# A change to a kernel

A Trainium2 kernel in raw Bass. Each change is traced through the code before it is run; then its result is given, and at the end why.

## The inputs

From the reference program:

~~~python
D_MODEL = 1024
BATCH = 1
SEQ = 512
DEPTH = 2
N_MIXERS = 2
NORM_EPS = 1e-6
MLA_HEADS = 8
MLA_Q_LORA = 384
MLA_KV_LORA = 256
MLA_NOPE = 128
MLA_ROPE = 64
MLA_V = 128
ROPE_THETA = 10000.0
ATTN_QBLOCK = 128
HG_HEADS = 8
HG_DK = D_MODEL // HG_HEADS
HG_DV = D_MODEL // HG_HEADS
HG_CHUNK = 64
PEER_HEADS = 8
PEER_NKEYS = 128
PEER_EXPERTS = PEER_NKEYS * PEER_NKEYS
PEER_QDIM = 256
PEER_HALF = PEER_QDIM // 2
PEER_TOPK = 16
PEER_TBLOCK = 128
kernel_name = 'hybrid_mla_hgrn2_peer'
_drawn_inputs = setup_inputs
def setup_inputs(seed: int = 0) -> dict:
    key = jax.random.key(seed)
    ks = jax.random.split(key, 20)
    n_a = (DEPTH + N_MIXERS - 1) // N_MIXERS
    n_b = DEPTH // N_MIXERS
    F = HG_HEADS * HG_DK
    E = HG_HEADS * HG_DV
    def nrm(k, shape, scale):
        return jax.random.normal(k, shape, jnp.float32) * scale
    def gain(k, shape):
        return 1.0 + 0.02 * jax.random.normal(k, shape, jnp.float32)
    return {
        'x': nrm(ks[0], (BATCH, SEQ, D_MODEL), 1.0),
        'positions': jnp.broadcast_to(jnp.arange(SEQ, dtype=jnp.int32), (BATCH, SEQ)),
        'ln_mix': gain(ks[1], (DEPTH, D_MODEL)),
        'ln_ffn': gain(ks[2], (DEPTH, D_MODEL)),
        'ln_final': gain(ks[3], (D_MODEL,)),
        'mla_w_in': nrm(ks[4], (n_a, D_MODEL, MLA_Q_LORA + MLA_KV_LORA + MLA_ROPE), D_MODEL ** -0.5),
        'mla_q_norm': gain(ks[5], (n_a, MLA_Q_LORA)),
        'mla_w_q_up': nrm(ks[6], (n_a, MLA_Q_LORA, MLA_HEADS * (MLA_NOPE + MLA_ROPE)), MLA_Q_LORA ** -0.5),
        'mla_kv_norm': gain(ks[7], (n_a, MLA_KV_LORA)),
        'mla_w_kv_up': nrm(ks[8], (n_a, MLA_KV_LORA, MLA_HEADS * (MLA_NOPE + MLA_V)), MLA_KV_LORA ** -0.5),
        'mla_w_out': nrm(ks[9], (n_a, MLA_HEADS * MLA_V, D_MODEL), (MLA_HEADS * MLA_V) ** -0.5),
        'hg_w_in': nrm(ks[10], (n_b, D_MODEL, 2 * F + 2 * E), D_MODEL ** -0.5),
        'hg_lb': nrm(ks[11], (DEPTH, F), 0.5),
        'hg_out_norm': gain(ks[12], (n_b, E)),
        'hg_w_out': nrm(ks[13], (n_b, E, D_MODEL), E ** -0.5),
        'peer_w_q': nrm(ks[14], (DEPTH, D_MODEL, PEER_HEADS * PEER_QDIM), D_MODEL ** -0.5),
        'peer_sub_keys': nrm(ks[15], (DEPTH, PEER_HEADS, 2, PEER_NKEYS, PEER_HALF), PEER_HALF ** -0.5),
        'peer_u': nrm(ks[16], (DEPTH, PEER_EXPERTS, D_MODEL), D_MODEL ** -0.5),
        'peer_v': nrm(ks[17], (DEPTH, PEER_EXPERTS, D_MODEL), (PEER_HEADS * PEER_TOPK) ** -0.5),
    }
def setup_inputs(seed=0):
    import zlib
    import numpy as np
    out = dict(_drawn_inputs(seed))
    spreads = {}
    factors = {'ln_mix': 3.158,
     'ln_ffn': 41.147,
     'ln_final': 9.027,
     'mla_q_norm': 8.0,
     'mla_kv_norm': 8.0,
     'hg_out_norm': 18.052}
    for name, (base, spread) in spreads.items():
        noise = np.random.default_rng([zlib.crc32(name.encode()), seed]).standard_normal(out[name].shape)
        drawn = base * np.exp(spread * noise) if base else spread * noise
        out[name] = __import__('jax').numpy.asarray(drawn.astype(out[name].dtype))
    for name, factor in factors.items():
        out[name] = (out[name] * factor).astype(out[name].dtype)
    return out
~~~

## The kernel

This version passes the check below. Parts that the changes do not touch are left out, as marked.

~~~python
from contextlib import ExitStack
import numpy as np
import concourse.bass as bass
from concourse import mybir
ALU = mybir.AluOpType
ACT = mybir.ActivationFunctionType
AX = mybir.AxisListType
F32 = mybir.dt.float32
F32R = mybir.dt.float32r
BF16 = mybir.dt.bfloat16
F16 = mybir.dt.float16
I32 = mybir.dt.int32
U32 = mybir.dt.uint32
P = 128
SEQ, DM = 512, 1024
# ... lines 16 to 20 left out
QC, VC = Q_LORA // P, KV_LORA // P
# ... lines 22 to 29 left out
LEVELS = 7
# ... lines 31 to 38 left out
RING = 4
# ... lines 40 to 58 left out
STREAM = [("z", 6), ("q_up", 5), ("k_up", 2), ("v_up", 2), ("mla_out", 8),
          ("pq0", 16), ("u0", NKEYS), ("v0", NKEYS),
          ("hg_q", 8), ("hg_f", 8), ("hg_i", 8), ("hg_g", 8), ("hg_out", 8),
          ("pq1", 16), ("u1", NKEYS), ("v1", NKEYS)]
BASE, N_TILES = {}, 0
for _name, _n in STREAM:
    BASE[_name] = N_TILES
# ... lines 66 to 69 left out
G_AT, G_COLS = {}, 0
for _name, _n in G_NAMES:
    G_AT[_name] = G_COLS
    G_COLS += _n
ARENA = 26304
M_SAME, M_LEVEL = SEQ, SEQ + P
M_IOTA = M_LEVEL + LEVELS * SEQ // 2
M_PAIR, M_COLS = M_IOTA + P, M_IOTA + P + 2 * TOPK
TIME = [*range(SEQ // 2), *range(SEQ - P - 1, SEQ // 2 - 1, -1), *range(SEQ - 1, SEQ - P - 1, -1)]
GATE_UNIT = 4096.0
def steps_before(tile, count, first, end):
    return count * min(max(tile - first, 0), end - first) // (end - first)
def quads_before(tile):
    return 4 * steps_before(tile, QUADS // 4, FIRST_QUAD, END_QUAD)
def group_at(group):
    return next(tile for tile in range(NKEYS) if quads_before(tile + 1) > 4 * group)
def octets_at(step):
    first = [FIRST_QUAD] + [group_at(g) + 1 for g in range(QUADS // 4 - 1)]
    return [2 * g + b for g, at in enumerate(first) for b in range(2) if step == at + b]
def dots_before(tile):
    first = FIRST_DVE_LOW - RING + 1
    return HK * min(max(tile - first, 0), NKEYS - first) // (NKEYS - first)
# ... lines 92 to 97 stand in the diff
def act_loads_before(step):
    return min(max(min(2 * (step - NKEYS + 3), ACTS_EARLY), step - NKEYS, 0), NKEYS)
def lows_before(n):
    return sum(not low_by_dve(k) for k in range(n)), sum(low_by_dve(k) for k in range(n))
class Banks:
    def __init__(self):
        self.bank, self.before, self.ready, self.frees = {}, {}, {}, {}
        self.signals = 0
        self.count = {"act": 0, "dve": 0, "exp": 0, "state": 0, "kd": 0, "sum": 0, "turn": 0, "gate": 0}
        self.turn, self.last, self.under = {}, {}, {}
    def add(self, key, frees, tile=None, banks=tuple(range(8))):
        n = self.turn.get(banks, 0)
        self.turn[banks] = n + 1
        bank = self.bank[key] = banks[n % len(banks)]
        self.before[key] = self.last.get(bank)
        self.last[bank] = key
        if tile is None:
            self.signals += 1
            self.ready[key] = ("ps_ready", self.signals)
        else:
            self.ready[key] = ("tile_used", tile + 1)
        self.count[frees] += 1
# ... lines 120 to 130 left out
def recurrence():
# ... lines 132 to 135 left out
    for n in range(8 * HEADS + 2):
        h, p = divmod(n, 8)
# ... lines 138 to 158 left out
def plan():
# ... lines 160 to 207 left out
    for n in range(8):
        b.add(("hg_q", n), "act", BASE["hg_q"] + n)
# ... lines 210 to 212 left out
    for what, h, p in recurrence():
        if what == "a":
            b.add(("a", h, p), "dve", None, (0, 1))
        elif what == "gate":
            if p == 0:
                b.add(("hg_g", h), "gate", BASE["hg_g"] + h, (6,))
        elif what not in ("values", "project"):
            b.add((what, h), *{"turn": ("turn", None, (4,)), "kd": ("kd", None, (4,)), "st": ("state", None, (5,)),
                               "ho": ("act", None, (7,))}[what])
    eight("hg_out", BASE["hg_out"] + 7, "dve", (0, 1, 2, 3, 6, 7, 5, 4))
    peer(1)
    return b
def model(nc, x, pos, consts, masks, gains, fgain, frows, mla_t, hg_t, pq_t, keys_t, u_t, u_rows, v_t, out):
    jobs = plan()
    ctx = ExitStack()
    with ctx:
# ... lines 229 to 231 left out
        def sem(name):
            if name not in sems:
                sems[name] = ctx.enter_context(nc.semaphore(name))
            return sems[name]
# ... lines 236 to 238 left out
        w_raw = sb("w_raw", [P, RING, 1024])
        w_hi = sb("w_hi", [P, RING, 1024], F32R)
        w_lo = sb("w_lo", [P, RING, 1024], F32R)
# ... lines 242 to 259 left out
        def f32(ap):
            return ap.bitcast(F32)
# ... lines 262 to 309 left out
        gk, gq, gb, gg_, gv = (cut(4096 * n, HEADS, SEQ) for n in range(5))
# ... lines 311 to 313 left out
        def level_keys(ap, m):
            return of_halves(ap, 0, SEQ // 2 + m, 2 * m, P // m, 1, m)
        def level_queries(ap, m):
            return of_halves(ap, m, SEQ // 2, 2 * m, P // m, 1, m)
# ... lines 318 to 333 left out
        hi_ready, pool_low, dve_low = sem("hi_ready"), sem("pool_low"), sem("dve_low")
# ... lines 335 to 351 left out
        def ready(eng, key):
            name, count = jobs.ready[key]
            eng.wait_ge(sem(name), count)
        def free(ins, key):
            return ins.then_inc(freed[jobs.frees[key][0]], 1)
        def was_freed(eng, key):
            frees, count = jobs.frees[key]
            eng.wait_ge(freed[frees], count)
        def wait_low(eng, n):
            by_pool, by_dve = lows_before(n)
            if low_by_dve(n):
                eng.wait_ge(dve_low, by_dve + 1)
            else:
                eng.wait_ge(pool_low, by_pool + 1)
        def row_landed(eng, layer, k):
            per_layer = len(range(k % ROWS, 2 * HK, ROWS))
            eng.wait_ge(row_in[k % ROWS], 16 * (per_layer * layer + k // ROWS + 1))
        def row_consumed(eng, layer, k):
            if k < HK:
                eng.wait_ge(sem("dotted"), HK * layer + k + 1)
            else:
                eng.wait_ge(sem("far_added"), HK * layer + k - HK + 1)
# ... lines 374 to 383 stand in the diff
        u_at, v_at = u_rows, v_t.rearrange("l c p d -> (l c p) d")
        blocks = {
            "z": mla_t, "pq0": pq_t[0], "u0": u_t[0], "v0": v_t[0], "hg_q": hg_t, "pq1": pq_t[1],
            "u1": u_t[1], "v1": v_t[1],
        }
        block = ctx.enter_context(nc.Block())
        @block.sync
        def _(sp):
            def load_tile(n, src, slot):
                if n >= RING:
                    wait_low(sp, n - RING)
                sp.dma_start(w_raw[:, slot, :], src).then_inc(landed[slot], 16)
            def load_range(name, count, first=0):
                tiles = blocks[name]
                for k in range(first, first + count):
                    load_tile(BASE[name] + k, tiles[k], (BASE[name] + k) % RING)
            for t in range(TT):
                sp.dma_start(resid[:, t, :], x[t * P:(t + 1) * P, :]).then_inc(x_in[t], 16)
            sp.dma_start(gain[:, :], gains).then_inc(sem("gain_in"), 16)
            load_range("z", 2)
            sp.dma_start(const[:, P:C_COLS], consts[:, P:C_COLS]).then_inc(sem("const_in"), 16)
# ... lines 405 to 407 left out
            def experts(layer):
# ... lines 409 to 411 left out
                was_freed(sp, ("mla_out", 7) if layer == 0 else ("hg_out", 7))
# ... lines 413 to 432 left out
                for s in range(2 * NKEYS + 8):
                    if s < NKEYS:
                        load_tile(bu + s, u[s], (bu + s) % RING)
                    elif s < 2 * NKEYS:
# ... lines 437 to 450 left out
            load_range("hg_q", 40)
# ... lines 452 to 461 left out
        def _(pool):
            def lows(first, end):
                for n in range(first, end):
                    pool.wait_ge(hi_ready, n + 1)
                    pool.tensor_tensor(w_lo[:, n % RING, :], w_raw[:, n % RING, :], f32(w_hi[:, n % RING, :]),
                                       ALU.subtract).then_inc(pool_low, 1)
            def gather(layer, first, end):
                for k in range(first, end):
                    if k >= ROWS:
                        row_consumed(pool, layer, k - ROWS)
                    elif layer:
                        row_consumed(pool, layer - 1, 2 * HK - 1)
                    at = row_at[:, k % HK:k % HK + 1]
                    pool.indirect_dma_start(row[k % ROWS], None, u_at if k < HK else v_at,
                                            bass.IndirectOffsetOnAxis(ap=at, axis=0))\
                        .then_inc(row_in[k % ROWS], 16)
            def gathers(layer):
                bu = BASE[f"u{layer}"]
                pool.wait_ge(sem("row_at"), layer + 1)
                pool.wait_ge(sem("far_scaled"), layer + 1)
                gather(layer, 0, EARLY_ROWS)
                lows(bu + FIRST_GATHER, bu + FIRST_DVE_LOW)
# ... lines 484 to 490 stand in the diff
                half, b = SEQ // 2, gb[:, h, :]
                if k == 0:
                    ins = pool.tensor_tensor(of_halves(d, 0, half, P, 2, 1, P),
                                             of_halves(b, P - 1, half, P, 2, 0, P),
                                             of_halves(b, 0, half, P, 2, 1, P), ALU.subtract)
                else:
                    m = P >> k
                    ins = pool.tensor_tensor(of_halves(d, 0, half, 2 * m, P // m, 1, 2 * m),
                                             of_halves(b, 0, half, 2 * m, P // m, 1, 2 * m),
                                             of_halves(b, m - 1, half + m, 2 * m, P // m, 0, 2 * m), ALU.subtract)
                ins.then_inc(sem("level_diff"), 1)
            lows(0, BASE["u0"] + FIRST_GATHER)
            gathers(0)
            lows(BASE["hg_q"], BASE["hg_g"] + 2)
            def head_roots(h):
                pool.wait_ge(sem("head_sq"), h + 1)
                pool.tensor_scalar(rstd[:, h, :], head_sum[:, h, :], P * EPS, None, ALU.add)\
                    .then_inc(sem("head_mean"), 1)
                pool.wait_ge(sem("head_mean"), h + 1)
                pool.tensor_tensor(rstd[:, h, :], rstd[:, h, :], minus_half, ALU.pow).then_inc(sem("head_rstd"), 1)
# ... lines 511 to 524 stand in the diff
            gathers(1)
        @block.scalar
        def _(act):
            step = [0]
            def chain(ins):
                step[0] += 1
                ins.then_inc(sem("act_step"), 1)
                act.wait_ge(sem("act_step"), step[0])
            def high(n, slot, lap):
                act.wait_ge(landed[slot], lap * 16 + 16)
                if n >= RING:
                    act.wait_ge(tile_used, n - (RING - 1))
                act.activation(w_hi[:, slot, :], w_raw[:, slot, :], ACT.Copy).then_inc(hi_ready, 1)
            def next_high(n):
                if n + RING < N_TILES:
                    high(n + RING, n % RING, (n + RING) // RING)
            def square_of_resid(k, i):
                t = tile_order(k)[i]
                if k >= 1:
                    act.wait_ge(sem("resid_done"), TT * (k - 1) + i + 1)
                else:
                    act.wait_ge(x_in[t], 16)
# ... lines 547 to 662 left out
            def experts(layer):
# ... lines 664 to 682 left out
                def gelu(c):
# ... lines 684 to 686 left out
                    elif layer:
# ... lines 688 to 737 left out
            for n in range(8):
                ready(act, ("hg_q", n))
                free(act.activation(gq[:, n, :], PSb(("hg_q", n)), ACT.Silu), ("hg_q", n))
                next_high(BASE["hg_q"] + n)
            for n in range(8):
                ready(act, ("hg_f", n))
                ins = free(act.activation(gb[:, n, :], PSb(("hg_f", n)), ACT.Sigmoid), ("hg_f", n))
                next_high(BASE["hg_f"] + n)
            for h in range(HEADS):
                act.wait_ge(sem("forget"), h + 1)
                if h >= 2:
                    act.wait_ge(sem("cumulated"), h - 1)
                act.activation(diff[:, h % 2, :], gb[:, h, :], ACT.Ln).then_inc(sem("forget_log"), 1)
                if h % 2:
                    next_high(BASE["hg_i"] + h // 2)
            next_high(BASE["hg_i"] + 4)
            next_high(BASE["hg_i"] + 5)
            def gate_tanh(h):
                ready(act, ("hg_g", h))
                act.activation(gg_[:, h, :], PSb(("hg_g", h)), ACT.Tanh, scale=0.5).then_inc(sem("gate_tanh"), 1)
            def values_out(n):
                ready(act, ("hg_i", n))
                free(act.activation(vrec[:, n // 2, (n % 2) * 512:(n % 2) * 512 + 512],
                                    PSb(("hg_i", n)), ACT.Copy), ("hg_i", n))
            def decay(h):
                act.wait_ge(sem("cumulated"), h + 1)
                if h >= 2:
                    was_freed(act, ("st", h - 2))
# ... lines 766 to 772 stand in the diff
                if k == 0:
                    act.activation(scaling(n), d, ACT.Exp).then_inc(sem("level_exp"), 1)
                    return
                m = P >> k
                by_part = scaling(n).rearrange("p (w s b m) -> p w s b m", w=2, s=2, m=m)
                act.activation(by_part[:, 0], level_keys(d, m), ACT.Exp, scale=-1.0)
                act.activation(by_part[:, 1], level_queries(d, m), ACT.Exp).then_inc(sem("level_exp"), 1)
            def head_squares(h):
                ready(act, ("ho", h))
                for c in range(TT):
                    t = slice(c * P, (c + 1) * P)
                    ins = act.activation(gk[:, h, t], PSb(("ho", h))[:, t], ACT.Square,
                                         accum_out=head_sum[:, h, c:c + 1])
                ins.then_inc(sem("head_sq"), 1)
            def head_scaled(h):
                act.wait_ge(sem("head_rstd"), h + 1)
                for c in range(TT):
                    t = slice(c * P, (c + 1) * P)
                    ins = act.activation(gq[:, h, t], PSb(("ho", h))[:, t], ACT.Copy, scale=rstd[:, h, c:c + 1])
                free(ins, ("ho", h))
            def gated_high(h):
                act.wait_ge(sem("gated"), h + 1)
                if h < 3:
                    act.wait_ge(sem("gate_room"), h + 1)
                act.activation(x_hi[:, h, :], gq[:, h, :], ACT.Copy).then_inc(sem("gated_high"), 1)
            for n in range(2):
                values_out(n)
            was_freed(act, ("hg_i", 1))
            decay(0)
            for n in range(2):
                level_exp(n)
            for n in range(2, 8):
                values_out(n)
            for h in range(HEADS):
# ... lines 807 to 814 stand in the diff
                             ("kd", h))
                        if h < HEADS - 1:
                            next_high(BASE["hg_g"] + h)
                    if k == 6 and h >= 1:
                        head_squares(h - 1)
                    if k == 1 and h >= 2:
                        head_scaled(h - 2)
                    if (h, k) in ((0, 2), (0, 3)):
                        next_high(BASE["hg_i"] + 4 + k)
                    if gate_finished(8 * h + k) is not None:
                        gate_tanh(gate_finished(8 * h + k))
                    if (h, k) in ((7, 0), (7, 2), (7, 4)):
                        gated_high(k // 2)
            gate_tanh(HEADS - 1)
            head_scaled(HEADS - 2)
            gated_high(3)
            gated_high(4)
            next_high(BASE["hg_g"] + HEADS - 1)
            gated_high(5)
            head_squares(HEADS - 1)
            gated_high(6)
            head_scaled(HEADS - 1)
            gated_high(7)
            for n in range(8 - APART):
                next_high(BASE["hg_out"] + n)
# ... lines 840 to 851 left out
        def _(dve):
            step = [0]
            def chain(ins):
                step[0] += 1
                ins.then_inc(sem("dve_step"), 1)
                dve.wait_ge(sem("dve_step"), step[0])
# ... lines 858 to 869 left out
                t = tile_order(k)[i]
                reciprocal_root(k, i)
                dve.tensor_scalar(scaled[:, t, :], resid[:, t, :], stat[:, t:t + 1], None, ALU.mult)\
                   .then_inc(sem("scaled"), 1)
            def norm(k, name=None, scale=scale_rows):
                for i in range(TT + 1):
                    if i == 1 and k in (2, 4):
                        scale(k, 0)
                    if i < TT and (i or k not in (2, 4)):
                        if name is not None:
                            add_to_resid(name, tile_order(k)[i])
                        if i >= 2 or i == 1 and k not in (2, 4):
                            scale(k, i - 1)
                        mean_square(k, i)
                    if i == TT:
                        scale(k, i - 1)
                if scale is not scale_rows:
                    return
                for c in range(KC):
                    g = G_AT[["mix0", "ffn0", "mix1", "ffn1"][k]] + c
                    dve.wait_ge(sem("x_high"), KC * k + c + 1)
# ... lines 891 to 896 stand in the diff
                    ready(dve, (name, n))
                    free(dve.tensor_tensor(part, part, PSb((name, n)), ALU.add), (name, n))
                was_freed(dve, (name, 2 * t + 1))
                dve.sem_inc(sem("resid_done"), 1)
            dve.memset(stat[:, 12:13], 1.0).then_inc(sem("one_made"), 1)
            dve.memset(kr[0][ROPE:P], 0.0)
            dve.memset(kr[1][0:ROPE], 0.0)
            norm(0)
            dve.wait_ge(sem("pos_in"), 16)
            dve.wait_ge(sem("const_in"), 16)
            angle, turns = tmp[:, 2, :], tmp[:, 3, :]
            dve.tensor_copy(turns, posi).then_inc(sem("pos_read"), 1)
            dve.wait_ge(sem("pos_read"), 1)
            chain(dve.tensor_scalar(angle, turns, const[:, C_INV:C_INV + 1], None, ALU.mult))
            def whole_turns(n):
                chain(dve.tensor_scalar(turns, angle, INV_2PI, 0.25 * n, ALU.mult, ALU.add))
                chain(dve.tensor_scalar(turns, turns, ROUNDER, None, ALU.add))
                chain(dve.tensor_scalar(turns, turns, ROUNDER, None, ALU.subtract))
            def within_turn(n):
                r = tmp[:, n, :]
                chain(dve.scalar_tensor_tensor(r, turns, -TWO_PI[0], angle, ALU.mult, ALU.add))
# ... lines 918 to 961 left out
            def latent_lows(ms):
                for m in ms:
                    dve.wait_ge(sem("latent_high"), m + 1)
                    dve.tensor_tensor(x_lo[:, m, :], zT[:, m, :], f32(x_hi[:, m, :]), ALU.subtract)\
                       .then_inc(sem("latent_low"), 1)
            queries, values = range(QC), range(QC, QC + VC)
            whole_turns(0)
            within_turn(0)
            sum_of_squares(queries)
            whole_turns(1)
            latent_mean(0)
            scale_latents(0, queries)
            sum_of_squares(values)
            latent_lows(queries)
# ... lines 976 to 1000 left out
            dve.tensor_tensor(lbt[:, 0:2, :], both, wide(lbt[:, 2, :], [P, 2, KC], 1), ALU.subtract)\
# ... lines 1002 to 1012 left out
            for n in range(4 * HEADS):
# ... lines 1014 to 1017 left out
                if n >= 6 and (n - 6) % 4 == 0:
                    h = (n - 6) // 4
                    dve.wait_ge(sem("o_high"), h + 1)
                    free(dve.tensor_tensor(x_lo[:, h, :], PSb(("o", h)), f32(x_hi[:, h, :]), ALU.subtract),
# ... lines 1022 to 1024 left out
            free(dve.tensor_tensor(x_lo[:, h, :], PSb(("o", h)), f32(x_hi[:, h, :]), ALU.subtract), ("o", h))
# ... lines 1026 to 1030 left out
            chain(dve.tensor_tensor(lbt[:, 1, :], lbt[:, 1, :], lbt[:, 0, :], ALU.subtract))
# ... lines 1032 to 1044 left out
            def route(layer, t):
# ... lines 1046 to 1075 left out
                dve.tensor_tensor(top[:, t], top[:, t], wide(gsum[:, 0:HEADS], [P, HEADS, TOPK], 2),
                                  ALU.subtract).then_inc(sem("top_less_max"), 1)
            def experts(layer):
                bu, bv = BASE[f"u{layer}"], BASE[f"v{layer}"]
                norm(2 * layer + 1, "mla_out" if layer == 0 else "hg_out")
# ... lines 1081 to 1103 left out
                def routes():
                    def twice(bank):
                        return wide(PS[:, bank, 0:D], [P, D, 2], 2)
                    dve.wait_ge(sem("routeT_ps"), 3 * layer + 2)
                    dve.tensor_copy(routeT[:, 0], twice(5))
                    chain(dve.tensor_copy(routeT[:, 1], twice(4)))
                    dve.wait_ge(sem("routeT_ps"), 3 * layer + 3)
                    chain(dve.tensor_scalar(routeT[:, 2], twice(6), GATE_UNIT, None, ALU.mult))
                    dve.scalar_tensor_tensor(routeT[:, 3], twice(6), GATE_UNIT, routeT[:, 2],
                                             ALU.mult, ALU.subtract).then_inc(sem("routeT"), 1)
                    dve.wait_ge(sem("routeT"), layer + 1)
                def make_onehots(o):
                    if o >= 2:
                        dve.wait_ge(gates_made, 4 + QUADS * layer + 2 * (o - 1))
                    full = [P, 8, P // 2, 2]
                    index = wide(iota_pairs, full, 1)
                    def slots(n):
                        return wide(routeT[:, n, 8 * o:8 * o + 8], full, 2)
                    def pairs(ap):
                        return ap.rearrange("p t (e w) -> p t e w", w=2)
                    if o or layer:
                        dve.wait_ge(onehots, QUADS // 2 * layer + o)
                    dve.tensor_tensor(pairs(onehot1[:, o % 2]), index, slots(0), ALU.is_equal)
                    chain(dve.tensor_tensor(pairs(same2), index, slots(1), ALU.is_equal))
# ... lines 1128 to 1137 stand in the diff
                    dve.scalar_tensor_tensor(r, r, 1.0, far_x, ALU.mult, ALU.mult,
                                             accum_out=far_act[:, k:k + 1]).then_inc(sem("dotted"), 1)
                def far_weights(b):
                    part = slice(b * HK // 4, (b + 1) * HK // 4)
                    dve.wait_ge(sem("far_gelu"), 4 * layer + b + 1)
                    chain(dve.tensor_tensor(far_w[:, part], far_gelu[:, part],
                                            top[:, FAR].rearrange("p h k -> p (h k)")[:, part], ALU.mult))
                def far_add(k):
                    row_landed(dve, layer, HK + k)
                    r = row[(HK + k) % ROWS]
                    if k:
                        dve.wait_ge(sem("far_added"), HK * layer + k)
                    dve.scalar_tensor_tensor(resid[:, FAR, :], r, far_w[:, k:k + 1], resid[:, FAR, :],
                                             ALU.mult, ALU.add).then_inc(sem("far_added"), 1)
                def make_product(c):
                    g = c // GF
                    dve.wait_ge(act_loaded[c % RING], 16 * (NKEYS // RING * layer + c // RING + 1))
                    if c % GF == 0:
                        dve.wait_ge(gate_loaded[g % 2], 16 * (GG // 2 * layer + g // 2 + 1))
                    if c >= RING:
                        dve.wait_ge(sem("product_low"), NKEYS * layer + c - RING + 1)
# ... lines 1159 to 1162 left out
                def product_low(c):
                    dve.wait_ge(sem("product_high"), NKEYS * layer + c + 1)
                    dve.tensor_tensor(product_at(x_lo, c), product[:, c % RING, :].rearrange("p (t n) -> p t n", n=P),
                                      product_at(f32(x_hi), c), ALU.subtract).then_inc(sem("product_low"), 1)
                for s in range(FIRST_DVE_LOW - RING + 1, 2 * NKEYS):
# ... lines 1168 to 1171 left out
                    for octet in octets_at(s):
                        make_onehots(octet)
                    if 0 <= s - (NKEYS - 2) < NKEYS:
                        product_low(s - (NKEYS - 2))
                    if 0 <= s - (NKEYS - 3) < NKEYS:
                        make_product(s - (NKEYS - 3))
                    for k in range(dots_before(s), dots_before(s + 1)):
                        far_dot(k)
                    for b in range(4):
                        if s == dots_done_by((b + 1) * HK // 4) + 3:
                            far_weights(b)
                    if s >= NKEYS:
                        for k in range(adds_before(s - NKEYS), adds_before(s - NKEYS + 1)):
                            far_add(k)
                    if s == NKEYS + FAR_STEPS:
                        dve.wait_ge(sem("far_added"), HK * (layer + 1))
                        dve.sem_inc(sem("resid_done"), 1)
                    if s == NKEYS + FAR_STEPS + 1:
                        mean_square(2 * layer + 2, 0)
                    if s + RING - 1 < 2 * NKEYS:
                        low(bu + s + RING - 1)
# ... lines 1193 to 1204 stand in the diff
            for h in range(HEADS):
                dve.wait_ge(sem("forget_log"), h + 1)
                early, late = slice(0, SEQ // 2), slice(SEQ // 2, SEQ)
                dve.tensor_tensor_scan(gb[:, h, early], keep[:, early], diff[:, h % 2, early], 0.0,
                                       ALU.mult, ALU.add)
                dve.tensor_tensor_scan(backward(gb[:, h, late]), keep[:, early], backward(diff[:, h % 2, late]), 0.0,
                                       ALU.mult, ALU.add).then_inc(sem("cumulated"), 1)
# ... lines 1212 to 1219 stand in the diff
                x = h * LEVELS + k - 1
                if x >= 2:
                    ready(dve, ("a", (x - 2) // LEVELS, (x - 2) % LEVELS + 1))
                m = P >> k
# ... lines 1224 to 1229 stand in the diff
            def mask_level(n):
                h, p = divmod(n, 8)
                ready(dve, ("a", h, p))
                if p == 0:
                    if h >= 2:
                        dve.wait_ge(sem("a_used"), h - 1)
                    free(dve.tensor_tensor(chunked(a_sb[:, h % 2, :]), chunked(PSb(("a", h, p))),
                                           same_place.unsqueeze(1).broadcast_to([P, TT, P]), ALU.mult),
                         ("a", h, p))
                    return
                was_freed(dve, ("a", h, p - 1))
                m, n = P >> p, SEQ // 2
                given = PSb(("a", h, p))[:, 0:n].rearrange("p (s b m) -> p s b m", s=2, m=m)
                where = mask_bits[:, M_LEVEL + n * (p - 1):M_LEVEL + n * p]
                free(dve.copy_predicated(level_queries(a_sb[:, h % 2, :], m),
                                         where.rearrange("p (s b m) -> p s b m", s=2, m=m), given), ("a", h, p))
            def states(h):
                ready(dve, ("st", h))
                st = PSb(("st", h))
                if h >= 1:
                    ready(dve, ("ho", h - 1))
# ... lines 1251 to 1256 left out
            def gate_silu(h):
                dve.wait_ge(sem("gate_tanh"), h + 1)
                free(dve.scalar_tensor_tensor(gg_[:, h, :], gg_[:, h, :], 1.0, PSb(("hg_g", h)), ALU.add, ALU.mult),
                     ("hg_g", h))
            def gated(h):
                ready(dve, ("turn", h))
                g = G_AT["out"] + h
                free(dve.scalar_tensor_tensor(gq[:, h, :], PSb(("turn", h)), gain[:, g:g + 1], gg_[:, h, :],
                                              ALU.mult, ALU.mult), ("turn", h))
                was_freed(dve, ("turn", h))
                dve.sem_inc(sem("gated"), 1)
            def gated_low(h):
                dve.wait_ge(sem("gated_high"), h + 1)
                dve.tensor_tensor(x_lo[:, h, :], gq[:, h, :], f32(x_hi[:, h, :]), ALU.subtract)\
                   .then_inc(sem("gated_low"), 1)
            for n in range(8 * HEADS):
                h, k = divmod(n, 8)
                if k == 0 and n >= 2:
                    mask_level(n - 2)
                scale_level(n)
                if k and n >= 2:
                    mask_level(n - 2)
                if gate_finished(n) is not None:
                    gate_silu(gate_finished(n))
                if k == 6:
                    dve.wait_ge(sem("decay"), h + 1)
                    states(h)
                if k == 7:
                    dve.wait_ge(sem("level_x"), (h + 1) * LEVELS)
                    dve.tensor_tensor(gq[:, h, :], gq[:, h, :], e_all[:, h % 2, :], ALU.mult)\
# ... lines 1287 to 1292 stand in the diff
            mask_level(8 * HEADS - 1)
            gated_low(3)
            gate_silu(7)
            gated(6)
            gated_low(4)
            gated_low(5)
            gated(7)
            gated_low(6)
            gated_low(7)
            experts(1)
            dve.wait_ge(sem("product_made"), 2 * NKEYS)
            dve.sem_inc(sem("final_free"), 1)
            def scale_half(t, half):
                w = slice(half * 512, half * 512 + 512)
                dve.scalar_tensor_tensor(final[:, t, w], resid[:, t, w], stat[:, t:t + 1], final_gain[:, w],
                                         ALU.mult, ALU.mult).then_inc(sem("final_made"), 1)
            def scale_final(i):
                t = tile_order(4)[i]
                reciprocal_root(4, i)
                for half in range(2):
                    scale_half(t, half)
            dve.wait_ge(sem("fgain_in"), 16)
# ... lines 1315 to 1339 left out
        def _(pe):
# ... lines 1341 to 1349 left out
            def across_normed(ps, slot, normed):
                for kc in range(KC + 1):
                    if kc < KC:
                        w = slice(kc * P, (kc + 1) * P)
                        pe.wait_ge(sem("x_high"), KC * normed + kc + 1)
                        pe.matmul(ps, w_hi[:, slot, w], x_hi[:, kc, :], start=kc == 0, stop=False)
                        pe.matmul(ps, w_lo[:, slot, w], x_hi[:, kc, :], start=False, stop=False)
                    if kc >= 1:
                        w = slice((kc - 1) * P, kc * P)
                        was_freed(pe, ("xT", normed, kc - 1))
                        mm = pe.matmul(ps, w_hi[:, slot, w], x_lo[:, kc - 1, :], start=False, stop=kc == KC)
                return mm
            def across(ps, slot, normed=None, first=0, last=KC):
# ... lines 1363 to 1365 left out
                for kc in range(first, last):
                    w = slice(kc * P, (kc + 1) * P)
                    mm = three(ps, w_hi[:, slot, w], w_lo[:, slot, w], x_hi[:, kc, 0:cols], x_lo[:, kc, 0:cols],
# ... lines 1369 to 1375 left out
            def half_row(name, kcs, x_at, kc, n):
# ... lines 1377 to 1380 left out
                return three(PSb((name, n)), x_hi[:, xc, t], x_lo[:, xc, t], w_hi[:, slot, w],
                             w_lo[:, slot, w], kc == 0, kc == kcs - 1)
# ... lines 1383 to 1435 left out
            def blocks_of(name, count, kcs, x_at):
                for m in range(count):
                    begin((name, m))
                    for kc in range(kcs):
# ... lines 1440 to 1446 left out
                        mm = three(PSb((name, m)), w_hi[:, n % RING, w], w_lo[:, n % RING, w],
# ... lines 1448 to 1508 left out
            def experts(layer):
# ... lines 1510 to 1557 left out
                def value_rows(c, n):
                    xh, xl = product_at(x_hi, c), product_at(x_lo, c)
                    key, w = (f"v{layer}", n), slice(n % 2 * 512, n % 2 * 512 + 512)
                    mm = three(PSb(key), xh[:, n // 2], xl[:, n // 2], w_hi[:, (bv + c) % RING, w],
                               w_lo[:, (bv + c) % RING, w], c == 0, c == NKEYS - 1)
# ... lines 1563 to 1591 left out
            for name in ("hg_q", "hg_f"):
                for m in range(8):
                    projection(name, m, 2 if name == "hg_q" else None)
            token_major("hg_i", 8, 0, lambda kc: None, APART)
            for what, h, p in recurrence():
                if what == "kd":
                    begin(("kd", h))
                    pe.wait_ge(sem("k_decayed"), h + 1)
# ... lines 1600 to 1603 left out
                elif what == "a":
                    begin(("a", h, p))
                    x = h * LEVELS + p - 1
                    if p:
                        pe.wait_ge(sem("level_x"), x + 1)
                    for c in range(TT // 2 if p else TT):
                        t, part = slice(c * P, (c + 1) * P), slice(c * P // 2, (c + 1) * P // 2)
                        if p:
                            queries = xx[:, x % 2, SEQ // 2:SEQ].rearrange("p (s n) -> p s n", s=2)[:, :, part]
                            given = PSb(("a", h, p))[:, 0:SEQ // 2].rearrange("p (s n) -> p s n", s=2)[:, :, part]
                            mm = pe.matmul(given, xx[:, x % 2, t], queries, start=True, stop=True)
                        else:
                            mm = pe.matmul(PSb(("a", h, p))[:, t], gk[:, h, t], gq[:, h, t], start=True,
                                           stop=True)
                    end(mm, ("a", h, p))
                elif what == "st":
# ... lines 1620 to 1627 left out
                elif what == "turn":
                    begin(("turn", h))
                    was_freed(pe, ("ho", h))
                    for c in range(TT):
                        mm = pe.transpose(PSb(("turn", h))[:, c * P:(c + 1) * P], gq[:, h, c * P:(c + 1) * P], ident)
                    end(mm, ("turn", h))
                elif what == "gate":
                    n = BASE["hg_g"] + h
                    w = slice(p * P, (p + 1) * P)
                    if p == 0:
                        wait_low(pe, n)
                        begin(("hg_g", h))
                    mm = three(PSb(("hg_g", h)), w_hi[:, n % RING, w], w_lo[:, n % RING, w], x_hi[:, p, :],
# ... lines 1641 to 1643 left out
                    if p == KC - 1:
                        end(mm, ("hg_g", h))
                elif what == "project":
                    for kc in (h, h + 1):
                        wait_low(pe, BASE["hg_out"] + kc)
                        pe.wait_ge(sem("gated_low"), kc + 1)
                        for n in p:
                            half_row("hg_out", 8, 0, kc, n)
                elif what == "values":
                    begin(("ho", h))
                    was_freed(pe, ("a", h, LEVELS))
# ... lines 1655 to 1659 left out
                else:
                    was_freed(pe, ("st", h))
                    pe.wait_ge(sem("q_decayed"), h + 1)
                    for c in range(1, TT):
                        t = slice(c * P, (c + 1) * P)
                        mm = pe.matmul(PSb(("ho", h))[:, t], gq[:, h, t], state[:, c - 1, :], start=False,
                                       stop=c == TT - 1, skip_group_check=True)
                    end(mm, ("ho", h))
            for kc in range(4):
                for n in range(4, 8):
                    mm = half_row("hg_out", 8, 0, kc, n)
                mm.then_inc(tile_used, 1)
            token_major("hg_out", 8, 0, lambda kc: pe.wait_ge(sem("gated_low"), kc + 1), APART, 4)
            experts(1)
def _constants():
# ... lines 1675 to 1685 left out
    for lv in range(LEVELS):
# ... lines 1687 to 1705 left out
def kernel(**inputs):
# ... lines 1707 to 1726 left out
    keys = a["peer_sub_keys"].reshape(2, 16, NKEYS, P).transpose(0, 3, 1, 2)
# ... lines 1728 to 1734 left out
    arrays = {
        "x": a["x"][0][TIME], "pos": a["positions"][..., TIME], "consts": consts, "masks": masks, "gains": gains,
        "fgain": a["ln_final"][None], "frows": a["ln_ffn"], "mla_t": mla_t, "hg_t": hg_t, "pq_t": pq_t, "keys_t": keys,
# ... lines 1738 to 1747 left out
~~~

## The check

Each version is built for the chip and then run in the instruction-level simulator with its race detector on. The run must end, and the outputs must be finite and agree with the reference within bounds. A version can fail by a data race, a semaphore race, a deadlock, NaN or inf, wrong values, a read of memory that it has not written, or a refusal by the build. The simulator fills memory that was never written with NaN and refuses most reads of bytes that still belong to an earlier tile.

## Change 1, to the kernel above

~~~diff
--- before.py
+++ after.py
@@ -92,6 +92,8 @@
 def dots_done_by(count):
     return next(t for t in range(NKEYS) if dots_before(t + 1) >= count)
 def low_by_dve(n):
+    if BASE["hg_q"] <= n < BASE["pq1"]:
+        return n in (BASE["hg_g"] + 5, BASE["hg_g"] + 7, BASE["hg_out"] + 1)
     return any(BASE[f"u{k}"] + FIRST_DVE_LOW <= n < BASE[f"v{k}"] + NKEYS for k in range(2))
 def adds_before(step):
     return min(HK * step // FAR_STEPS, HK)
@@ -374,10 +376,10 @@
         def scaling(n):
             return PS[:, 2 + n % 2, :]
         def scaling_used(eng, n):
-            if n >= 0 and n % 8 == 0:
-                eng.wait_ge(sem("k_decayed"), n // 8 + 1)
+            if n >= 0 and n % LEVELS == 0:
+                eng.wait_ge(sem("k_decayed"), n // LEVELS + 1)
             elif n >= 0:
-                eng.wait_ge(sem("level_x"), n // 8 * LEVELS + n % 8)
+                eng.wait_ge(sem("level_x"), n // LEVELS * LEVELS + n % LEVELS)
         def product_at(ap, c):
             r, col = (c % RING % 2) * 4, D if c % RING < 2 else 0
             return ap[:, r:r + DENSE_T, col:col + P]
@@ -484,7 +486,7 @@
                 pool.wait_ge(sem("routed"), layer + 1)
                 gather(layer, EARLY_ROWS, 2 * HK)
             def take_diff(n):
-                h, k = divmod(n, 8)
+                h, k = divmod(n, LEVELS)
                 if n >= 2:
                     pool.wait_ge(sem("level_exp"), n - 1)
                 d = diff[:, n % 2, :]
@@ -511,14 +513,17 @@
             pool.wait_ge(sem("cumulated"), HEADS)
             pool.memset(minus_half, -0.5).then_inc(sem("exponent_made"), 1)
             pool.wait_ge(sem("exponent_made"), 1)
+            low_at = {8: ("hg_g", 2), 14: ("hg_g", 3), 20: ("hg_g", 4), 28: ("hg_g", 6), 40: ("hg_out", 0),
+                      52: ("hg_out", 2)}
             for n in range(8 * HEADS):
-                take_diff(n)
-                if n % 8 == 0 and n >= 16:
-                    head_roots(n // 8 - 2)
-                if n in (6, 9, 11):
-                    lows(BASE["hg_g"] + n // 3, BASE["hg_g"] + n // 3 + 1) if n < 11 else                         lows(BASE["hg_g"] + RING, BASE["hg_g"] + RING + 1)
-                elif n >= 16 and n % 8 == 0:
-                    lows(BASE["hg_g"] + RING + n // 8 - 1, BASE["hg_g"] + RING + n // 8)
+                h, k = divmod(n, 8)
+                if k < LEVELS:
+                    take_diff(LEVELS * h + k)
+                if k == 0 and h >= 2:
+                    head_roots(h - 2)
+                if n in low_at:
+                    name, m = low_at[n]
+                    lows(BASE[name] + m, BASE[name] + m + 1)
             head_roots(HEADS - 2)
             head_roots(HEADS - 1)
             lows(BASE["hg_out"] + RING - 1, BASE["u1"] + FIRST_GATHER)
@@ -766,7 +771,7 @@
                     act.wait_ge(sem("q_decayed"), h - 1)
                 act.activation(e_all[:, h % 2, :], gb[:, h, :], ACT.Exp).then_inc(sem("decay"), 1)
             def level_exp(n):
-                h, k = divmod(n, 8)
+                h, k = divmod(n, LEVELS)
                 act.wait_ge(sem("level_diff"), n + 1)
                 scaling_used(act, n - 2)
                 d = diff[:, n % 2, :]
@@ -807,8 +812,8 @@
                 if h >= 1:
                     decay(h)
                 for k in range(8):
-                    if 8 * h + k >= 2:
-                        level_exp(8 * h + k)
+                    if k < LEVELS and LEVELS * h + k >= 2:
+                        level_exp(LEVELS * h + k)
                     if k == 5:
                         ready(act, ("kd", h))
                         free(act.activation(kdT.rearrange("p a b -> p (a b)"), PSb(("kd", h)), ACT.Copy),
@@ -891,6 +896,10 @@
                     free(dve.scalar_tensor_tensor(x_lo[:, c, :], PSb(("xT", k, c)), gain[:, g:g + 1],
                                                   f32(x_hi[:, c, :]), ALU.mult, ALU.subtract),
                          ("xT", k, c))
+            def low(n):
+                dve.wait_ge(hi_ready, n + 1)
+                dve.tensor_tensor(w_lo[:, n % RING, :], w_raw[:, n % RING, :], f32(w_hi[:, n % RING, :]),
+                                  ALU.subtract).then_inc(dve_low, 1)
             def add_to_resid(name, t):
                 for n in (2 * t, 2 * t + 1):
                     part = resid[:, t, (n % 2) * 512:(n % 2) * 512 + 512]
@@ -1128,10 +1137,6 @@
                     dve.tensor_tensor(pairs(onehot2[:, o % 2, 0]), pairs(same2), slots(2), ALU.mult)
                     dve.tensor_tensor(pairs(onehot2[:, o % 2, 1]), pairs(same2), slots(3), ALU.mult)\
                        .then_inc(onehots, 1)
-                def low(n):
-                    dve.wait_ge(hi_ready, n + 1)
-                    dve.tensor_tensor(w_lo[:, n % RING, :], w_raw[:, n % RING, :], f32(w_hi[:, n % RING, :]),
-                                      ALU.subtract).then_inc(dve_low, 1)
                 def far_dot(k):
                     row_landed(dve, layer, k)
                     r = row[k % ROWS]
@@ -1193,12 +1198,12 @@
             experts(0)
             norm(2, "v0")
             out_gain = gain[:, G_AT["out"]:G_AT["out"] + HEADS]
-            chain(dve.tensor_scalar(out_gain, out_gain, 0.5 * P ** 0.5, None, ALU.mult))
+            chain(dve.tensor_scalar(out_gain, out_gain, -0.5 * P ** 0.5, None, ALU.mult))
             for h in range(HEADS):
                 was_freed(dve, ("hg_f", h))
                 chain(dve.tensor_scalar(gb[:, h, :], gb[:, h, :], lbt[:, 3, h:h + 1], lbt[:, 1, h:h + 1],
                                         ALU.mult, ALU.add))
-                chain(dve.tensor_scalar(gk[:, h, :], gb[:, h, :], -1.0, 1.0, ALU.mult, ALU.add))
+                chain(dve.tensor_scalar(gk[:, h, :], gb[:, h, :], 1.0, None, ALU.subtract))
                 dve.tensor_scalar(gb[:, h, :], gb[:, h, :], SMALLEST_F, None, ALU.max)\
                    .then_inc(sem("forget"), 1)
             dve.wait_ge(sem("mask_in"), 16)
@@ -1212,8 +1217,9 @@
             dve.wait_ge(sem("cumulated"), HEADS)
             def scale_level(n):
                 h, k = divmod(n, 8)
-                d = scaling(n)
-                dve.wait_ge(sem("level_exp"), n + 1)
+                d = scaling(LEVELS * h + k)
+                if k < LEVELS:
+                    dve.wait_ge(sem("level_exp"), LEVELS * h + k + 1)
                 if k == 0:
                     dve.tensor_tensor(kdec, gk[:, h, :], d, ALU.mult).then_inc(sem("k_decayed"), 1)
                     return
@@ -1224,6 +1230,12 @@
                 factor = d.rearrange("p (w s b m) -> p w s b m", w=2, s=2, m=m)
                 keys = xx[:, x % 2, 0:SEQ // 2].rearrange("p (b s m) -> p s b m", s=2, m=m)
                 queries = xx[:, x % 2, SEQ // 2:SEQ].rearrange("p (s b m) -> p s b m", s=2, m=m)
+                if k == LEVELS:
+                    dve.tensor_copy(keys, level_keys(gk[:, h, :], m))
+                    dve.scalar_tensor_tensor(queries, level_queries(gk[:, h, :], m), 1.0,
+                                             level_queries(gq[:, h, :], m), ALU.add, ALU.mult)\
+                        .then_inc(sem("level_x"), 1)
+                    return
                 dve.tensor_tensor(keys, level_keys(gk[:, h, :], m), factor[:, 0], ALU.mult)
                 dve.tensor_tensor(queries, level_queries(gq[:, h, :], m), factor[:, 1], ALU.mult)\
                    .then_inc(sem("level_x"), 1)
@@ -1287,6 +1299,8 @@
                        .then_inc(sem("q_decayed"), 1)
                 if k == 5 and h >= 2:
                     gated(h - 2)
+                if k == 3 and h in (2, 4, 6):
+                    low(BASE["hg_g"] + 5 + (h - 2) if h < 6 else BASE["hg_out"] + 1)
                 if (h, k) in ((7, 1), (7, 3), (7, 5)):
                     gated_low(k // 2)
             mask_level(8 * HEADS - 2)
~~~

### Trace

1. Hunks in order.
 - `low_by_dve`: in `hg_q..pq1`, three tiles (hg_g+5, hg_g+7, hg_out+1) move to `dve_low`.
 - `scaling_used`: the index base becomes LEVELS=7 (PSUM banks 2 and 3; `k_decayed`, `level_x`).
 - `take_diff`: `divmod(n, 7)`; `diff`, `level_diff`, `level_exp`.
 - Pool loop: table `low_at`, seven diffs a head, `head_roots` at k=0.
 - `level_exp` and the ACT loop: seven exps a head.
 - `low` moves up to the outer vector scope.
 - `out_gain` is negated, and `gk` becomes f-1.
 - `scale_level`: k=7 no longer reads an exp; a copy and a fused op write `xx`.
 - DVE loop: `low` at (2,3), (4,3), (6,3).

2. Numbers of level 7. Here m = 128>>7 = 1. The old difference at a key position is b minus itself, so its factor is 1. At a query it is one step of the log forget, so its factor is f. New: keys = gk and queries = (gk+1)*gq = f*gq. The clamp at `SMALLEST_F` is applied to `gb` only, which differs negligibly unless f is tiny. This agrees with the old values apart from the sign of `gk`.

3. Sign. `gk` = f-1 = -(1-f). It enters once in each of: the p=0 product `gk`·`gq`, the keys of each level, and `kdec`, hence the state. The whole head output is negated. `head_squares` squares it, `head_scaled` scales it, and `gated` multiplies by `gain`, which now carries -0.5. The two minus signs cancel.

4. Exp indices. ACT does 0 and 1 ahead, then `if k < LEVELS and LEVELS * h + k >= 2`: h=0 gives 2..6, h=1 gives 7..13, h=7 gives 49..55. Pool makes diffs 0..55. DVE waits `level_exp >= 7h+k+1` for k<7. All three series have 56 members with the same meaning.

5. Do banks 2 and 3 stay guarded? Exp n waits for the use of n-2. For n-2=7: 7%7=0, so `k_decayed >= 2`, which is head 1's k=0. For n-2=13: `level_x >= 7+6 = 13`, and head 1 k=6 has x=12, whose increment makes 13. For n-2=6: `level_x >= 6`, head 0 k=6. The last, n-2=53: head 7 k=4, value 53, and x=52 makes 53. ACT therefore writes a bank only after DVE's last read of it, so no collision arises here. `diff[n % 2]` is rewritten after `level_exp >= n-1`, meaning exp n-2 is complete; that holds too.

6. New operands. `tensor_copy(keys, level_keys(gk...))` and the fused op read SBUF and write `xx`, over the same views as the old products. `xx[x % 2]` is guarded by `ready(dve, ("a", ...x-2))`, placed before the new branch. The `level_x` increment is on the second op, and VectorE is a strict FIFO, so the copy is ahead of it. `low` is defined before both uses in the same function.

7. Counters of the lows. Pool's order: through hg_g+1, then hg_g+2, 3, 4, 6, hg_out+0, hg_out+2, then from hg_out+3. DVE: at h=2, 5+0=5; at h=4, 5+2=7; at h=6, hg_out+1. Each engine takes its own tiles in rising order, and `wait_low` counts by kind. Each tile is done exactly once, so both counters keep their meaning.

8. Are the lows placed after their highs can occur? `lows` waits `hi_ready >= n+1`, one increment per tile in order. ACT's `next_high(m)` makes the high of m+4. In the recurrence: hg_i+6 at (0,2) gives hg_g+2, and hg_i+7 at (0,3) gives hg_g+3. Then, inside `if k == 5`, `next_high(BASE["hg_g"] + h)` gives hg_g+4+h:
 - h=0, slot 5: hg_g+4
 - h=1, slot 13: hg_g+5
 - h=2, slot 21: hg_g+6
 - h=3, slot 29: hg_g+7
 - h=4, slot 37: hg_out+0
 - h=5, slot 45: hg_out+1
 - h=6, slot 53: hg_out+2

9. First and middle entries. Pool slot 8 wants hg_g+2 (ACT slot 2); slot 14 wants hg_g+3 (slot 3); slot 20 wants hg_g+4 (slot 5); slot 28 wants hg_g+6 (slot 21); slot 40 wants hg_out+0 (slot 37). DVE slot 19 wants hg_g+5 (slot 13), slot 35 wants hg_g+7 (slot 29), slot 51 wants hg_out+1 (slot 45). Each high comes in an earlier slot than its low.

10. Last entry: `52: ("hg_out", 2)`. Slot 52 is h=6, k=4. Pool does `take_diff(7*6+4 = 46)`, then `lows(BASE["hg_out"] + 2, ...)`, which waits `hi_ready >= BASE["hg_out"] + 3`. That increment comes from ACT slot 53, one slot later. Can ACT reach it? At (6,5) ACT first runs `level_exp(7*6+5 = 47)`, whose first instruction is `act.wait_ge(sem("level_diff"), n + 1)`, that is 48. Increment 48 belongs to `take_diff(47)`, which Pool issues at slot 53, after the low on which it is stopped.

11. Is there an escape? Pool's waits stand in its own instruction stream, so `take_diff(47)` is not issued past the wait. ACT likewise does not pass its wait. Could the high of hg_out+2 come from elsewhere? Hg_g has 8 tiles, so hg_out+2 = hg_g+10 = (hg_g+6)+4, and only `next_high(hg_g+6)` makes it. The loop after the recurrence starts at `next_high(BASE["hg_out"] + 0)`, which is hg_out+4, and `next_high(hg_g+7)` makes hg_out+3. `hi_ready` is raised once a tile, so no surplus can stand in. The removed code took this tile at Pool slot 56 (4+7-1 = 10), behind slot 53. The cycle is Pool waits for ACT's high, ACT waits for Pool's diff 47.

12. The rest. DVE's `low(hg_out+1)` at slot 51 needs exps up to (6,3)=45 and the high of ACT slot 45; both lie before the stop. DVE then stops at (6,5) on `level_exp >= 48`. The left-out lines of `recurrence` and `gate_finished` cannot supply diff 47 or that high.

13. Weighing. Arithmetic, sign, banks, `diff` reuse and low counters hold. The one fault is the `low_at` entry 52, a closed circle between two in-order queues, present on every schedule. No race or wrong value is found ahead of it. The forecast is that the run stops in head 6 of the recurrence with Pool waiting on `hi_ready` and ACT on `level_diff`.

Verdict before the run: it deadlocks (chance of passing: 3 in 100).

### Result

The version deadlocked.

~~~text
DeadlockException: Deadlock detected!
simulate(): machine quiescent with 29 timeline(s) still parked — deadlock:
  core 0 I-1194: parked on SemWait { wait: SyncWait { sync_type: semaphore, id: 111, ant_name: Some("pool_low"), wait_mode: sem_ge_imm, wait_value: Some(107), wait_reg: None }, receive_overhead_ns: 0 }
  core 0 I-14194: parked on SemWait { wait: SyncWait { sync_type: semaphore, id: 162, ant_name: Some("level_exp"), wait_mode: sem_ge_imm, wait_value: Some(48), wait_reg: None }, receive_overhead_ns: 11 }
  core 0 I-27078: parked on SemWait { wait: SyncWait { sync_type: semaphore, id: 106, ant_name: Some("kd_freed"), wait_mode: sem_ge_imm, wait_value: Some(7), wait_reg: None }, receive_overhead_ns: 29 }
  core 0 I-3582: parked on SemWait { wait: SyncWait { sync_type: semaphore, id: 110, ant_name: Some("hi_ready"), wait_mode: sem_ge_imm, wait_value: Some(330), wait_reg: None }, receive_overhead_ns: 35 }
[cut]
~~~

## Trying a fix

Steps 10 and 11 found it: Pool at slot 52 waits `hi_ready` 330, which is 327 + 3 for hg_out+2, while ACT waits `level_exp`'s `level_diff`. The message's `level_exp` 48 is the wait for exp 47. Entry 52 must follow ACT's slot 53; 56 restores the removed code's place.

~~~diff
--- before.py
+++ after.py
@@ -515,5 +515,5 @@
             pool.wait_ge(sem("exponent_made"), 1)
             low_at = {8: ("hg_g", 2), 14: ("hg_g", 3), 20: ("hg_g", 4), 28: ("hg_g", 6), 40: ("hg_out", 0),
-                      52: ("hg_out", 2)}
+                      56: ("hg_out", 2)}
             for n in range(8 * HEADS):
                 h, k = divmod(n, 8)
~~~

At slot 56 Pool has already issued diffs 47, 48 and 49, so ACT can pass exp 47 at slot 53 and make the high of hg_out+2. Pool's tile order and the counts of both low semaphores stay the same. The first use of that low follows `gated_low(2)` at slot 61, so the later place starves nobody. What remains is a fault in the tail of head 6 or head 7, or in the numbers, which the stop hid; the trace's checks of banks and sign make that unlikely. Chance of passing: 88 in 100.

The patched version passed the check.

The patch cures the fault: the run ends and the outputs agree within the bounds in the simulator; the patched version was not run on a chip. It gives up only the earlier place of this low. The try's "must follow ACT's slot 53" is stricter than the code: entry 53 would do as well, because `take_diff(47)` stands before `lows` in that slot. In the try's cause, "ACT waits `level_exp`'s `level_diff`" means `level_diff` 48, awaited inside `level_exp(47)`. The printed lines show Pool's wait for `hi_ready` 330 and DVE's for `level_exp` 48; ACT's wait is not among them and follows from the code. The try's "first use" overlooks `wait_low(sp, n - RING)`: SP's load of hg_out+6 also waits for this low.

## Why change 1 failed

The deciding rule comes from the code: each engine meets its waits in program order. Before the change Pool took this low at slot 56, behind diff 53, so ACT could reach the high. The Trainium skill's page "Debugging Trainium Hangs" names an unsatisfiable set of semaphore waits as a usual cause of a kernel-level hang, so a chip would hang too (not run).

The trace in hindsight. The forecast was right, and steps 8, 10 and 11 decided it. Step 12 placed DVE's stop at (6,5) as printed, and set aside the left-out parts of `recurrence` and `gate_finished` without needing them. The patched version keeps the sign change, the new level 7 and the seven-per-head counts, so its pass supports steps 2 to 7 as far as the simulator checks.

To carry over. When work that waits on another engine's signal is moved to an earlier slot of an in-order stream, find the slot where that signal is made and what it waits for first. If that includes something the moved work now stands in front of, the two streams lock.
